# A change to a kernel

A Trainium2 kernel in Tile. Each change is traced through the code before it is run; then its result is given, and at the end why.

## The inputs

From the reference program:

~~~python
D_MODEL = 1024
BATCH = 1
SEQ = 256
DEPTH = 2
HEAD_DIM = 64
EPS = 1e-6
SWA_Q_HEADS = 8
SWA_KV_HEADS = 2
SWA_GROUP = SWA_Q_HEADS // SWA_KV_HEADS
WINDOW = 128
BLOCK = 128
SWA_WIDTH = SWA_Q_HEADS * HEAD_DIM
KV_WIDTH = SWA_KV_HEADS * HEAD_DIM
SSM_WIDTH = D_MODEL // 2
SSM_GROUP_CH = 16
SSM_GROUPS = SSM_WIDTH // SSM_GROUP_CH
SSM_STATE = 64
DT_MIN = 0.001
DT_MAX = 0.1
EVEN_IN = SWA_WIDTH + 2 * KV_WIDTH + SSM_WIDTH
EVEN_MIX = SWA_WIDTH + SSM_WIDTH
SB_HEADS = D_MODEL // HEAD_DIM
SB_WIDTH = SB_HEADS * HEAD_DIM
SB_BLOCK = 128
D_FF = -(-8 * D_MODEL // (3 * 256)) * 256
N_EVEN = (DEPTH + 1) // 2
N_ODD = DEPTH // 2
DEPTH_2 = 1
GLA_HEADS = 4
GLA_DK = 64
GLA_DV = 128
GLA_LOWRANK = 16
GLA_TAU = 16.0
GLA_CHUNK = 64
MOBA_HEADS = 8
MOBA_DH = 64
MOBA_BLOCK = 256
MOBA_TOPK = 3
MOBA_QCHUNK = 128
REL_BUCKETS = 32
REL_MAX_DIST = 128
MEM_LEN = 256
MEM_HEADS = 4
MEM_DH = 128
N_GROUPS = 4
EXPERTS_PER_GROUP = 8
N_EXPERTS = N_GROUPS * EXPERTS_PER_GROUP
def setup_inputs(seed=0):
    out = dict(first_inputs(seed))
    for name, value in second_inputs(seed + 1).items():
        if name != "x":
            out[name + "_2"] = value
    return out
def setup_inputs(seed=0):
    import zlib
    import numpy as np
    out = dict(_drawn_inputs(seed))
    spreads = {}
    factors = {'even_norm': 3.682,
     'q_norm': 5.761,
     'k_norm': 8.0,
     'sinks': 4.31,
     'ssm_a_re': 56.502,
     'ssm_c_im': 2.692,
     'ssm_b_glu': 8.0,
     'odd_norm': 2.729,
     'g_mem_2': 8.0,
     'g_mix_2': 3.109,
     'b_alpha_2': 3.601,
     'g_gla_head_2': 3.69,
     'g_cross_2': 8.0,
     'b_router_group_2': 28.896,
     'b_router_expert_2': 57.288,
     'g_final_2': 8.057,
     'g_moe_2': 8.0,
     'w_router_group_2': 2.77,
     'w_router_expert_2': 2.835}
    for name, (base, spread) in spreads.items():
        noise = np.random.default_rng([zlib.crc32(name.encode()), seed]).standard_normal(out[name].shape)
        drawn = base * np.exp(spread * noise) if base else spread * noise
        out[name] = __import__('jax').numpy.asarray(drawn.astype(out[name].dtype))
    for name, factor in factors.items():
        out[name] = (out[name] * factor).astype(out[name].dtype)
    return out
~~~

## The kernel

This version passes the check below. Parts that the changes do not touch are left out, as marked.

~~~python
import math
from contextlib import ExitStack
import numpy as np
import concourse.bass as bass
import concourse.tile as tile
from concourse import mybir
F32 = mybir.dt.float32
F32R = mybir.dt.float32r
BF16 = mybir.dt.bfloat16
I32 = mybir.dt.int32
AF = mybir.ActivationFunctionType
OP = mybir.AluOpType
AX = mybir.AxisListType
PSUM = bass.MemoryType.PSUM
P = 128
S = 256
D = 1024
EPS = 1e-6
NEG = -1e30
DFF = 2816
CAP = 64
# ... lines 22 to 37 left out
class K:
    def __init__(self, tc, a, out, stop=None):
        self.tc, self.nc, self.a, self.out, self.stop = tc, tc.nc, a, out, stop
        self.ctx = ExitStack()
        self.tg = 0
    def pool(self, name, bufs=1, ctx=None, **kw):
        if kw.get("space") != bass.MemoryType.DRAM:
            kw["reuse_waits"] = "tile"
        return (ctx or self.ctx).enter_context(self.tc.tile_pool(name=name, bufs=bufs, **kw))
    def b8_of(self, pool):
        return lambda: pool.tile([P, 2048], F32, tag="b8", name="b8")
    def b8(self, name, dt=F32):
# ... lines 50 to 52 left out
    def ps(self, name="ps"):
        return self.psum.tile([P, 512], F32, tag="ps", name=name)
# ... lines 55 to 59 left out
    def mm(self, out, lhsT, rhs, start, stop, **kw):
        self.lastmm = self.nc.tensor.matmul(out, lhsT, rhs, start=start, stop=stop, **kw).ins
# ... lines 62 to 66 left out
    def load(self, src):
        n1, n2 = src.shape[1], src.shape[2]
        w = self.wtile(n1, n2)
        self.nc.sync.dma_start(w, src)
        return w
    def wtile(self, n1, n2):
        self.nw += 1
        return self.wrot[self.nw % len(self.wrot)]().rearrange("p (a b) -> p a b", a=n1)
    def grow(self, name, nw, nh, nt, ctx=None):
        ctx = ctx or self.ctx
        keep = self.wrot, self.hrot, self.trot
# ... lines 78 to 85 left out
            self.hrot, self.nh = [lambda: pool.tile([P, 2048], F32R, tag="wh", name="wh")] * nh + self.hrot, -1
# ... lines 87 to 89 left out
        ctx = ExitStack()
        keep = self.wrot, self.hrot, self.nw, self.nh
# ... lines 92 to 94 left out
        self.wrot, self.hrot, self.nw, self.nh = self.wbase, self.hbase, -1, -1
# ... lines 96 to 126 left out
    def put_split(self, h, l, src, eng=None):
        return (self.nc.scalar.activation(h, src, AF.Copy).ins,
                (eng or self.nc.vector).tensor_tensor(l, src, h.bitcast(F32), op=OP.subtract).ins)
    def rsqrt(self, y, v, scale, pool, v2=None):
        V = self.nc.vector
# ... lines 132 to 140 left out
        V.tensor_scalar(yi, x.bitcast(I32), 1, None, op0=OP.arith_shift_right)
        V.tensor_scalar(xh, x, -0.5, None, op0=OP.mult)
        V.tensor_scalar(yi, yi, -1, 0x5F3759DF, op0=OP.mult, op1=OP.add)
        for _ in range(3):
# ... lines 145 to 151 left out
        return bass.AP(tensor=src.tensor, offset=src.offset, ap=[[0, P], [1, n]])
    def gain(self, src, q=None):
        g = self.gpool.tile([P, D], F32, tag="gain", name="gain")
        (q or self.nc.gpsimd).dma_start(g, self.bcast_row(src, D))
        return g
    def inv_rms(self, xt):
        ss = self.small.tile([P, 2], F32, tag="ss", name="ss")
        for c in range(2):
            junk = self.junkp.tile([P, 512], BF16, tag="junk", name="junk")
            self.nc.scalar.activation(junk, xt[:, c * 512:(c + 1) * 512], AF.Square, scale=1.0 / 32,
                                      accum_out=ss[:, c:c + 1])
        r = self.small.tile([P, 1], F32, tag="rstd", name="rstd")
        self.rsqrt(r, ss[:, 0:1], None, self.small, ss[:, 1:2])
        return r
    def xT_pair(self, name):
        return (self.xpool.tile([P, 8, S], F32R, tag="xTh", name=name + "h"),
                self.xpool.tile([P, 8, S], F32R, tag="xTl", name=name + "l"))
# ... lines 169 to 173 left out
    def gemm_ts(self, ps, halves, xp, cs=(0, 1)):
# ... lines 175 to 186 left out
    def ffn(self, x, i):
        nc, a = self.nc, self.a
        V = nc.vector
        wg, wu, wd = a["ffn_w_gate"][i], a["ffn_w_up"][i], a["ffn_w_down"][i]
# ... lines 191 to 196 left out
        nrm = self.norm = Norm(self, x, a["ffn_norm"][i], "fx")
        xp = nrm.xp
        yield
        with ExitStack() as ctx:
            acc = self.accs(ctx)
# ... lines 202 to 206 left out
            for j in range(n):
# ... lines 208 to 227 left out
                if 0 < j < n - 1:
                    piece = down(j - 1)
                    for t in range(2):
                        self.accumulate(acc, [piece], t, j == 1, False)
            self.nh = -1
            late = [down(n - 2), down(n - 1)]
            self.finish(x, acc, late, False)
    def ktiles(self, m):
        return [(m[0][:, k], m[1][:, k]) for k in range(m[0].shape[1])]
    def residual(self, x, acc, t, c):
        xs = x[:, t, c * 512:(c + 1) * 512]
        self.nc.vector.tensor_tensor(xs, xs, acc[t][c], op=OP.add)
    def accumulate(self, acc, pieces, t, first, last, cs=(0, 1)):
        ts = slice(t * P, (t + 1) * P)
        k = [(lhs[f], wp[f]) for lhs, wp in pieces for f in range(len(lhs))]
        for c in cs:
            cols = slice(c * 512, (c + 1) * 512)
            for i, ((lh, ll), (wh, wl)) in enumerate(k):
                self.mm3(acc[t][c], (lh[:, ts], ll[:, ts]), (wh[:, 0, cols], wl[:, 0, cols]),
                         first and i == 0, last and i == len(k) - 1)
    def out_proj(self, x, pieces, mp, skew=1, hooks=(), acc=None):
        ctx = ExitStack()
        acc = acc or self.accs(ctx)
        n = len(mp) // 2
        late = []
        for j in range(n):
# ... lines 254 to 256 left out
            if j < n - 1 - skew:
                for t in range(2):
                    self.accumulate(acc, [piece], t, j == 0, False)
            else:
                late.append(piece)
        self.finish(x, acc, late, len(late) == n)
        ctx.close()
    def finish(self, x, acc, late, first):
        self.norm = None
        self.pre_next()
        def done(t, c):
# ... lines 268 to 273 stand in the diff
        done(0, 0)
        done(0, 1)
        done(1, 0)
        self.accumulate(acc, late, 1, first, True, (1,))
        done(1, 1)
    def even(self, x):
        nc, a = self.nc, self.a
        ctx = ExitStack()
# ... lines 282 to 292 left out
        g = self.gain(a["even_norm"][0], nc.scalar)
# ... lines 294 to 297 left out
        for i in range(8):
            self.mm(warm[:, 0:P], self.ones, self.ones, True, True)
# ... lines 300 to 302 left out
        tu.append(self.load_cols(w, 1024))
        s5.load_rest()
        nrm = Norm(self, x, None, "ex", g=g)
        nrm.keep(s5.work().rearrange("p (t n) -> p t n", t=2))
        xp = nrm.xp
        for t in range(2):
            for c in range(2):
                nrm.part(t, c)
# ... lines 311 to 321 left out
        after = self.last[0]
# ... lines 323 to 333 left out
        for j in range(3):
# ... lines 335 to 344 left out
            pv = pq[j].rearrange("p (t h d) -> p t h d", t=2, d=64)
# ... lines 346 to 399 left out
        keep = self.hrot
        self.xgbuf = s5.work
# ... lines 402 to 423 left out
        ss = pool.tile([P, 2, 10], F32, tag="qss", name="qss")
        for t in range(2):
            for h in range(10):
                junk = self.junkp.tile([P, 512], BF16, tag="junk", name="junk")
# ... lines 428 to 461 left out
        self.last = self.put_split(mix[:, 0, :, ts], mix[:, 1, :, ts], o.rearrange("p (k n) -> p k n", k=4))
# ... lines 463 to 470 left out
        src = []
# ... lines 472 to 514 left out
        V = nc.vector
# ... lines 516 to 518 left out
        nrm = self.norm = Norm(self, x, a["odd_norm"][0], "ox")
        xp = nrm.xp
        yield
        ctx = ExitStack()
# ... lines 523 to 589 left out
                      acc=[[self.ps("acc") for _ in range(2)] for _ in range(2)])
        pctx.close()
        ctx.close()
    def stick(self, pp, q, k, v, mix, i):
        nc = self.nc
        V = nc.vector
# ... lines 596 to 603 left out
        nc.scalar.activation(e, e, AF.Exp, scale=-1.0)
        nc.scalar.activation(e, e, AF.Ln, bias=1.0)
        V.scalar_tensor_tensor(sp, zv, 0.0, e, op0=OP.max, op1=OP.add)
# ... lines 607 to 618 left out
        ps = z[:, 0]
        for par in range(2):
            pr = slice(64 * par, 64 * par + 64)
            hs = slice((2 * i + par) * 64, (2 * i + par) * 64 + 64)
# ... lines 623 to 625 left out
    def bias_table(self, tp, ctx):
        nc = self.nc
        bias = tp.tile([P, 8, 256], F32, name="bias")
        oh = self.b8("oh")
        val, oh = oh[0:8, 512:1024], oh[0:33, 0:512]
# ... lines 631 to 636 left out
        ps = self.pa("bt")
# ... lines 638 to 642 left out
        nc.gpsimd.dma_start(bias, bass.AP(tensor=dv.tensor, offset=dv.offset, ap=[[1, P], [512, 8], [1, 256]]))
        return bias
    def mixer(self, x):
        nc, a = self.nc, self.a
        V, G = nc.vector, nc.gpsimd
# ... lines 648 to 650 left out
        nrm = self.norm = Norm(self, x, a["g_mix_2"][0], "mx")
        xp = nrm.xp
        yield
        ctx = ExitStack()
        self.grow("m", 0, 0, 4, ctx)
        mp = self.pool("mix", 1, ctx)
# ... lines 657 to 671 left out
        pr = [self.ps("r") for _ in range(2)]
        for c in range(2):
            for j in range(2):
                self.gemm_ts(pr[j], w0[j], xp, (c,))
                if c + j == 0:
                    nrm.part(1, 1)
        r, R = nrm.both()
        Rb = R[:, None].to_broadcast([P, 2, S])
        for j in range(2):
            for t in range(2):
                nc.scalar.activation(rg[:, t, j * 256:(j + 1) * 256], pr[j][:, t * 256:(t + 1) * 256], AF.Silu,
                                     scale=r[:, t:t + 1])
        self.seg = mp.tile([P, 512], F32, name="seg")
        nc.gpsimd.memset(self.seg, 1.0)
        nc.gpsimd.memset(self.seg.rearrange("p (m c) -> p m c", c=64)[:, :, 0:1], 0.0)
        self.causal64 = mp.tile([P, 64], F32, name="causal64")
        nc.gpsimd.memset(self.causal64, 1.0)
        for g in range(2):
# ... lines 690 to 695 stand in the diff
        G.dma_start(bal, a["b_alpha_2"][0].rearrange("(f p) -> p f", p=P))
        wlr = mp.tile([P, 8, 16], F32)
        G.dma_start(wlr, w[:, 1536:1552].rearrange("(k p) n -> p k n", p=P))
        ggl = mp.tile([P, 512], F32)
        G.dma_start(ggl, bass.AP(tensor=a["g_gla_head_2"].tensor, offset=a["g_gla_head_2"].offset,
# ... lines 701 to 703 left out
        for j in range(2):
            ps = self.ps("gv")
            ts(ps, 512 + j * 256)
            for t in range(2):
                nc.scalar.activation(vg[:, t, j * 256:(j + 1) * 256], ps[:, t * 256:(t + 1) * 256], AF.Copy,
                                     scale=r[:, t:t + 1])
        for t in range(2):
            G.tensor_tensor(rg[:, t], rg[:, t], ggl, op=OP.mult)
        memn = self.mem_norm()
        next(memn)
        ps = self.ps("alr")
# ... lines 715 to 719 left out
        ps = self.ps("la")
# ... lines 721 to 724 left out
        for f in range(2):
            fs = slice(f * S, (f + 1) * S)
# ... lines 727 to 730 left out
        nc.scalar.activation(d1, d1, AF.Ln, bias=1.0)
        V.scalar_tensor_tensor(la, la, 0.0, d1, op0=OP.min, op1=OP.subtract)
        V.tensor_tensor_scan(cum, self.seg, la, 0.0, op0=OP.mult, op1=OP.add)
# ... lines 734 to 741 left out
        nc.scalar.activation(e2, d1, AF.Exp, scale=-1.0 / 16)
        nc.scalar.activation(e1, d1, AF.Exp, scale=1.0 / 16)
        nc.scalar.activation(e3, d2, AF.Exp, scale=-1.0 / 16)
        nc.scalar.activation(e4, cum, AF.Exp, scale=1.0 / 16)
        qb = self.b8("gqk").rearrange("p (i n) -> p i n", i=4)
        q, qs, ks, kl = [qb[:, i] for i in range(4)]
        V.scalar_tensor_tensor(two(q), two(psk[0]), 0.125, Rb, op0=OP.mult, op1=OP.mult)
        V.tensor_tensor(two(kr), two(psk[1]), Rb, op=OP.mult)
        V.tensor_tensor(ks, kr, e2, op=OP.mult)
        V.tensor_tensor(qs, q, e1, op=OP.mult)
        V.tensor_tensor(kl, kr, e3, op=OP.mult)
        V.tensor_tensor(q, q, e4, op=OP.mult)
        og = mp.tile([P, 2, 4, S], F32R, name="og")
        gla = self.gla(mp, q, qs, ks, kl, vg, rg, e4, og)
        bias = self.bias_table(op, octx)
# ... lines 757 to 808 left out
        keep = self.hrot
# ... lines 810 to 824 left out
        ps = self.pa("mo")
# ... lines 826 to 834 left out
        V = nc.vector
# ... lines 836 to 851 left out
        ps = self.pa("klT")
# ... lines 853 to 879 left out
        os_, sq = o[:, 0], o[:, 1]
# ... lines 881 to 900 left out
        ss = mp.tile([P, 8], F32, name="gss")
# ... lines 902 to 943 left out
    def mem(self, x):
        nc, a = self.nc, self.a
        V = nc.vector
# ... lines 947 to 951 left out
        nrm = self.norm = Norm(self, x, a["g_cross_2"][0], "cx")
        xp = nrm.xp
        yield
        self.nw = 0
        lq.append(self.load_cols(wq, 256))
        lv = [self.load_cols(wkv, 512 + j * 256) for j in range(2)]
        ctx = ExitStack()
        self.grow("ch", 0, 4, 0, ctx)
        mp = self.pool("mem", 1, ctx)
# ... lines 961 to 966 left out
        for j in range(2):
# ... lines 968 to 972 left out
            V.tensor_tensor(k[:, 2 * j:2 * j + 2], ps.rearrange("p (t n) -> p t n", t=2),
                            Rm[:, None].to_broadcast([P, 2, S]), op=OP.mult)
        wp = [[self.split(w[:, :, f * P:(f + 1) * P]) for f in range(2)] for w in lq]
        for j in range(2):
# ... lines 977 to 979 left out
            if j == 0:
                r, R = nrm.both()
            V.tensor_tensor(qT[:, 2 * j:2 * j + 2], ps.rearrange("p (t n) -> p t n", t=2),
                            R[:, None].to_broadcast([P, 2, S]), op=OP.mult)
        bp = self.b8_of(self.pool("memb", 2, ctx))
        att = [self.cross(mp, bp(), t, qT, k, v, om) for t in range(2)]
        for j in range(2):
# ... lines 987 to 991 left out
            for t in range(2):
                nc.scalar.activation(v[:, t, j * 256:(j + 1) * 256], ps[:, t * 256:(t + 1) * 256], AF.Copy,
                                     scale=rm[:, t:t + 1])
# ... lines 995 to 1001 left out
    def cross(self, pool, b, t, qT, k, v, om):
        ts = slice(t * P, (t + 1) * P)
# ... lines 1004 to 1008 left out
        yield
        ps = self.pa("co")
        for i, h in enumerate(self.parity(4)):
            for b in range(2):
                self.mm(ps[:, h * P:(h + 1) * P], v[:, b, h * P:(h + 1) * P], pT[:, b, i], b == 0, b == 1)
        self.put_split(om[:, 0, :, ts], om[:, 1, :, ts], ps.rearrange("p (k n) -> p k n", k=4))
    def first_of(self, pool, ge, seg, n):
        V = self.nc.vector
        c = pool.tile([P, 2, n], F32, name="fo_c", tag=f"fo_c{n}")
        o = pool.tile([P, 2, n], F32, name="fo_o", tag=f"fo_o{n}")
        V.tensor_tensor_scan(c.rearrange("p t n -> p (t n)"), seg[:, 0:2 * n], ge.rearrange("p t n -> p (t n)"), 0.0,
# ... lines 1020 to 1069 stand in the diff
        nc, a = self.nc, self.a
# ... lines 1071 to 1141 stand in the diff
            for t in range(2):
                for i in range(2):
                    e = 2 * p + i
                    V.tensor_scalar(ow[:, t, i * CAP:(i + 1) * CAP], io, rk[:, t, e:e + 1], Wt[:, t, e:e + 1],
                                    op0=OP.is_equal, op1=OP.mult)
            ps = self.ps("owT")
            for t in range(2):
                nc.tensor.transpose(ps[:, t * P:(t + 1) * P], ow[:, t], self.ident)
# ... lines 1150 to 1161 stand in the diff
                for c in range(2):
                    ch = [self.load(w[2 * p + i, c * 512:(c + 1) * 512, :].rearrange("(k p) n -> p k n", p=P))
                          for i in range(2)]
                    for k in range(4):
                        for i in range(2):
                            self.mm(ps[64 * i:64 * i + 64, :], xe[:, 4 * c + k, 64 * i:64 * i + 64],
# ... lines 1168 to 1217 stand in the diff
        V.tensor_copy(mi, mx)
        most = nc.values_load(mi, min_val=0, max_val=S)
        wg, wu, wd = (a[n][0] for n in ("w_exp_gate_2", "w_exp_up_2", "w_exp_down_2"))
        with tc.If(most > CAP):
# ... lines 1222 to 1228 stand in the diff
                for t in range(2):
                    for c in range(2):
# ... lines 1231 to 1251 stand in the diff
                                nc.scalar.activation(hT[:, f], hT[:, f], AF.Silu)
# ... lines 1253 to 1280 stand in the diff
    def consts(self):
        nc = self.nc
        cp = self.cpool
        self.ones = cp.tile([P, P], F32, name="ones")
        nc.vector.memset(self.ones, 1.0)
        self.ident = cp.tile([P, P], F32, name="ident")
        nc.gpsimd.memset(self.ident, 1.0)
        nc.gpsimd.affine_select(out=self.ident, in_=self.ident, pattern=[[-1, P]], compare_op=OP.is_equal,
                                fill=0.0, base=0, channel_multiplier=1)
# ... lines 1290 to 1296 stand in the diff
        a = self.a
# ... lines 1298 to 1303 stand in the diff
    def run(self):
        nc, a = self.nc, self.a
        self.cpool = self.pool("const")
        self.small = self.pool("small", 2)
        self.gpool = self.pool("gain", 1)
        self.junkp = self.pool("junk", 1)
        self.xpool = self.pool("xT", 1)
        self.nw = self.nh = self.nt = 0
        self.hold, self.low = [], None
        self.wrot, self.hrot, self.trot = [], [], []
        self.grow("a", 3, 4, 0)
        self.wbase, self.hbase, self.hbpool = self.wrot, self.hrot, self.hpool
        self.psum = self.pool("psum", 4, space=PSUM)
        x = self.cpool.tile([P, 2, D], F32, name="x")
        self.consts()
        self.nrm = self.pool("nrm", 1, side="right")
# ... lines 1320 to 1322 left out
        names = [name for name, _ in stages]
        stages = stages[:names.index(self.stop)] if self.stop in names else stages
        self.nexts = [s for _, s in stages]
# ... lines 1326 to 1330 left out
        self.trot = [self.b8_of(self.pool(f"bt{i}", 1, side="right")) for i in range(2)]
        self.xgbuf = self.trot[0]
        for _, stage in stages:
            if stage in self.nexts:
                self.pre_next()
            for _ in stage:
# ... lines 1337 to 1339 left out
                self.memctx.close()
            for t in range(2):
                nc.sync.dma_start(self.out[0, t * P:(t + 1) * P, :], x[:, t])
        self.ctx.close()
# ... lines 1344 to 1362 stand in the diff
            k.nc.scalar.activation(self.xp[0][sl], pv, AF.Copy)
        else:
            ins = k.put_split(self.xp[0][sl], self.xp[1][sl], pv)
            if self.pool is k.nrm:
                k.hold = list(ins)
    def keep(self, xg):
        self.xg, self.kept = xg, True
    def rms(self):
        k, nc, pool = self.k, self.k.nc, self.pool
        V = nc.vector
        ss = pool.tile([P, 2, 2], F32, tag="nss", name="nss")
        for t in range(2):
            for c in range(2):
                junk = k.junkp.tile([P, 512], BF16, tag="junk", name="junk")
                nc.scalar.activation(junk, self.x[:, t, c * 512:(c + 1) * 512], AF.Square, scale=1.0 / 32,
                                     accum_out=ss[:, t, c:c + 1])
        V.tensor_tensor(ss[:, :, 0], ss[:, :, 0], ss[:, :, 1], op=OP.add)
# ... lines 1380 to 1385 stand in the diff
        dg = pool.tile([P, 2, P], F32, tag="ndg", name="ndg")
        V.tensor_tensor(dg, k.ident[:, None].to_broadcast([P, 2, P]), r[:, :, None].to_broadcast([P, 2, P]),
                        op=OP.mult)
        ps = k.ps("R")
        k.mm(ps[:, 0:S], k.ones, dg.rearrange("p t n -> p (t n)"), True, True)
        R = pool.tile([P, S], F32, tag="nR", name="nR")
        nc.scalar.activation(R, ps[:, 0:S], AF.Copy)
        return R
    def both(self):
        r = self.rms()
        return r, self.spread(r)
class S5:
# ... lines 1398 to 1409 left out
    def zeros(self):
        k, G = self.k, self.nc.gpsimd
        self.T = self.fp.tile([P, 2, 16, 64], F32, name="T")
        self.Q = self.fp.tile([P, 2, 16, 5, 32], F32, name="Q")
        G.memset(self.Q.rearrange("p c s k q -> p (c s k q)"), 0.0)
# ... lines 1415 to 1417 left out
    def load_b(self):
        nc, a = self.nc, self.k.a
        self.bn = self.r0[:, 1024:1536].rearrange("p (c s q) -> p c s q", c=2, s=16)
        for c, n in enumerate(("ssm_b_re", "ssm_b_im")):
            nc.sync.dma_start(self.bn[:, c], bass.AP(tensor=a[n].tensor, offset=a[n].offset,
# ... lines 1423 to 1439 left out
    def cmul(self, out, f, y, n):
        V = self.nc.vector
        t1 = self.tp.tile([P, n, 16], F32, tag="cm1", name="cm1")
        t2 = self.tp.tile([P, n, 16], F32, tag="cm2", name="cm2")
# ... lines 1444 to 1452 left out
        V = nc.vector
# ... lines 1454 to 1456 left out
        ps = k.pa("s5p")
# ... lines 1458 to 1464 left out
        V.tensor_tensor(th, ai, dt, op=OP.mult)
        V.tensor_tensor(adt, ar, dt, op=OP.mult)
# ... lines 1467 to 1485 left out
        den, t1, t2, t3 = sm("den"), cx("t1", 2), cx("t2", 2), cx("t3")
# ... lines 1487 to 1494 left out
        V.tensor_tensor(t1, t1, t2, op=OP.add)
# ... lines 1496 to 1504 left out
        V.tensor_tensor(self.mag4, mag, mag, op=OP.mult)
        V.tensor_tensor(self.mag4, self.mag4, self.mag4, op=OP.mult)
# ... lines 1507 to 1514 left out
        V, G = nc.vector, nc.gpsimd
# ... lines 1516 to 1548 left out
        V = nc.vector
# ... lines 1550 to 1562 left out
        self.D0 = k.gpool.tile([P, D], F32, tag="gain", name="D0").rearrange("p (s a) -> p s a", s=16)
# ... lines 1564 to 1567 left out
        self.cd = cd = sp.tile([P, 2, 16, 16], F32, name="cd")
# ... lines 1569 to 1578 left out
        ps = k.pa("s5d")
# ... lines 1580 to 1584 left out
        G = nc.gpsimd
        self.KT = k.xpool.tile([P, 16, 4, 32], F32, tag="xTh", name="KT")
        self.clear = G.memset(self.KT.rearrange("p s b q -> p (s b q)"), 0.0).ins
        self.ub = self.work()
        Q, cd, d2 = self.Q, self.cd, self.d2
# ... lines 1590 to 1636 left out
        self.pv, self.H = {}, {}
    def states_in(self, j):
        pv = self.k.ps("v").rearrange("p (c t a) -> p c t a", c=2, t=4)
# ... lines 1640 to 1642 left out
        self.pv[j] = pv
    def step(self, j):
        nc, k = self.nc, self.k
        V = nc.vector
# ... lines 1647 to 1649 left out
        A, Gs, H = w8[:, 0:2], w8[:, 2], w8[:, 3]
        rot = self.T[:, :, None, 4 * j:4 * j + 4].rearrange("p i c t a -> p i c (t a)").to_broadcast([P, 2, 2, 256])
        pv = self.pv[j].rearrange("p c t a -> p c (t a)")
# ... lines 1653 to 1676 left out
        V = nc.vector
# ... lines 1678 to 1730 left out
~~~

## The check

Each version is built for the chip and then run in the instruction-level simulator with its race detector on. The run must end, and the outputs must be finite and agree with the reference within bounds. A version can fail by a data race, a semaphore race, a deadlock, NaN or inf, wrong values, a read of memory that it has not written, or a refusal by the build. The simulator fills memory that was never written with NaN and refuses most reads of bytes that still belong to an earlier tile. Tile gives a tile its slot at its first write; tiles of one tag take their slots in the order in which the code first writes them, while other ready work may be reordered; a deadlock over slots is found when the kernel is built.

## Change 1, to the kernel above

~~~diff
--- before.py
+++ after.py
@@ -268,6 +268,8 @@
             self.residual(x, acc, t, c)
             if self.norm and (t, c) != (1, 1):
                 self.norm.part(t, c)
+                if self.norm.fast:
+                    self.norm.rms_part(t, c)
         for i, piece in enumerate(late):
             self.accumulate(acc, [piece], 0, first and i == 0, i == len(late) - 1)
         self.accumulate(acc, late, 1, first, True, (0,))
@@ -690,6 +692,7 @@
             pr = slice(64 * g, 64 * g + 64)
             nc.gpsimd.affine_select(out=self.causal64[pr], in_=self.causal64[pr], pattern=[[1, 64]],
                                     compare_op=OP.is_ge, fill=0.0, base=0, channel_multiplier=-1)
+        G.tensor_tensor(self.wr, self.wr, self.gcol[:, :, None].to_broadcast([P, 8, 36]), op=OP.mult)
         wau = mp.tile([16, 256], F32)
         G.dma_start(wau, a["w_alpha_up_2"][0])
         bal = mp.tile([P, 2], F32)
@@ -1020,50 +1023,47 @@
                              op0=OP.mult, op1=OP.add)
         V.scalar_tensor_tensor(o, c, 1.0, ge, op0=OP.is_equal, op1=OP.mult)
         return o
-    def route(self, pool, lg, seg4, seg32):
+    def route(self, pool, lg, seg4, seg8):
         nc = self.nc
         V = nc.vector
         gl, el = lg[:, :, 0:4], lg[:, :, 4:36]
         def t2(name, *n):
             return pool.tile([P, 2, *n], F32, name=name)
+        def groups(m):
+            return m.rearrange("p t (g e) -> p t g e", g=4)
         def over(m, n):
-            return m[:, :, None].to_broadcast([P, 2, n])
-        gm, ngm, eg, gs = t2("gm"), t2("ngm"), t2("eg", 4), t2("gs")
+            return m[..., None].to_broadcast(list(m.shape) + [n])
+        m1, m2, gm = t2("m1", 4), t2("m2", 4), t2("gm")
+        e32, ge, em = t2("e32", 32), t2("ge", 4), t2("em", 32)
+        V.tensor_reduce(m1, groups(el), axis=AX.X, op=OP.max)
         V.tensor_reduce(gm, gl, axis=AX.X, op=OP.max)
-        ge = t2("ge", 4)
+        V.tensor_tensor(groups(e32), groups(el), over(m1, 8), op=OP.is_ge)
         V.tensor_tensor(ge, gl, over(gm, 4), op=OP.is_ge)
+        o1 = self.first_of(pool, e32, seg8, 32)
         og = self.first_of(pool, ge, seg4, 4)
-        pen = t2("pen", 4)
-        V.tensor_scalar(pen, og, 1.0, -NEG, op0=OP.subtract, op1=OP.mult)
-        em = t2("em", 32)
-        V.tensor_tensor(em.rearrange("p t (g e) -> p t g e", g=4), el.rearrange("p t (g e) -> p t g e", g=4),
-                        pen[:, :, :, None].to_broadcast([P, 2, 4, 8]), op=OP.add)
-        m1, m2, e32 = t2("m1"), t2("m2"), t2("e32", 32)
-        V.tensor_reduce(m1, em, axis=AX.X, op=OP.max)
-        V.tensor_tensor(e32, em, over(m1, 32), op=OP.is_ge)
-        o1 = self.first_of(pool, e32, seg32, 32)
-        A, Wt = t2("A", 32), t2("Wt", 32)
-        V.scalar_tensor_tensor(em, o1, 2.0 * NEG, em, op0=OP.mult, op1=OP.add)
-        V.tensor_copy(A, o1)
-        V.tensor_reduce(m2, em, axis=AX.X, op=OP.max)
-        V.tensor_tensor(e32, em, over(m2, 32), op=OP.is_ge)
-        o2 = self.first_of(pool, e32, seg32, 32)
-        V.tensor_tensor(A, A, o2, op=OP.add)
+        V.scalar_tensor_tensor(em, o1, 2.0 * NEG, el, op0=OP.mult, op1=OP.add)
+        V.tensor_reduce(m2, groups(em), axis=AX.X, op=OP.max)
+        V.tensor_tensor(groups(o1), groups(o1), over(og, 8), op=OP.mult)
+        V.tensor_tensor(groups(e32), groups(em), over(m2, 8), op=OP.is_ge)
+        o2 = self.first_of(pool, e32, seg8, 32)
+        V.tensor_tensor(groups(o2), groups(o2), over(og, 8), op=OP.mult)
+        A, Wt = pool.tile([P, 2, 32], BF16, name="A"), t2("Wt", 32)
+        V.tensor_tensor(A, o1, o2, op=OP.add)
         yield A
+        ngm, eg, gs = t2("ngm"), t2("eg", 4), t2("gs")
         V.tensor_scalar(ngm, gm, -1.0, None, op0=OP.mult)
         for t in range(2):
             nc.scalar.activation(eg[:, t], gl[:, t], AF.Exp, bias=ngm[:, t:t + 1], accum_out=gs[:, t:t + 1])
         V.reciprocal(gs, gs)
-        p2, d, w2 = t2("p2"), t2("d"), t2("w2")
+        p2, d = t2("p2", 4), t2("d", 4)
         V.tensor_tensor(p2, m2, m1, op=OP.subtract)
         nc.scalar.activation(p2, p2, AF.Exp)
         V.tensor_scalar(d, p2, 1.0, None, op0=OP.add)
         V.reciprocal(d, d)
-        V.tensor_tensor(d, d, gs, op=OP.mult)
-        V.tensor_tensor(w2, d, p2, op=OP.mult)
-        V.tensor_tensor(Wt, A, o2, op=OP.subtract)
-        V.tensor_tensor(Wt, Wt, over(d, 32), op=OP.mult)
-        V.tensor_tensor(o2, o2, over(w2, 32), op=OP.mult)
+        V.tensor_tensor(d, d, over(gs, 4), op=OP.mult)
+        V.tensor_tensor(p2, d, p2, op=OP.mult)
+        V.tensor_tensor(groups(Wt), groups(o1), over(d, 8), op=OP.mult)
+        V.tensor_tensor(groups(o2), groups(o2), over(p2, 8), op=OP.mult)
         V.tensor_tensor(Wt, Wt, o2, op=OP.add)
         yield Wt
     def moe(self, x):
@@ -1071,71 +1071,67 @@
         V = nc.vector
         wg, wu, wd = (a[n][0] for n in ("w_exp_gate_2", "w_exp_up_2", "w_exp_down_2"))
         xT = self.xpool.tile([P, 8, S], F32, tag="xTh", name="rT")
-        nrm = self.norm = Norm(self, x, a["g_moe_2"][0], None, [xT])
-        xg = self.trot[-1]().rearrange("p (t n) -> p t n", t=2)
-        nrm.keep(xg)
+        nrm = self.norm = Norm(self, x, None, None, [xT])
+        nrm.fast = True
         wr, br = self.wr, self.br
         yield
         ctx = ExitStack()
-        nw = 9
+        nw = 11
         wpool = self.pool("moew", nw, ctx)
-        rp = self.pool("moer", 2, ctx)
         mp = self.pool("moe", 1, ctx)
         b, hb = self.wbase[0], self.hbpool
-        self.wrot = ([lambda: self.xpool.tile([P, 2048], F32, tag="xTl", name="w")] + [b] * 3
-                     + [lambda: hb.tile([P, 2048], F32, tag="wh", name="w")] * 4
-                     + [lambda: wpool.tile([P, 2048], F32, tag="w", name="w")] * nw
-                     + [self.trot[0], lambda: self.xpool.tile([P, 2048], F32, tag="xTh", name="w")])
+        mw = [lambda: wpool.tile([P, 2048], F32, tag="w", name="w")] * nw
+        self.wrot = (self.trot + mw[:1] + [lambda: self.xpool.tile([P, 2048], F32, tag="xTl", name="w")] + [b] * 3
+                     + [lambda: hb.tile([P, 2048], F32, tag="wh", name="w")] * 4 + mw[1:]
+                     + [lambda: self.xpool.tile([P, 2048], F32, tag="xTh", name="w")])
         self.nw = -1
         io = mp.tile([P, CAP], F32)
-        nc.gpsimd.iota(io, pattern=[[1, CAP]], base=0, channel_multiplier=0, allow_small_or_imprecise_dtypes=True)
-        seg4 = mp.tile([P, 2, 4], F32)
-        seg32 = mp.tile([P, 2, 32], F32)
-        for q in (seg4, seg32):
+        nc.gpsimd.iota(io, pattern=[[1, CAP]], base=1, channel_multiplier=0, allow_small_or_imprecise_dtypes=True)
+        seg4 = mp.tile([P, 8], F32)
+        seg8 = mp.tile([P, 64], F32)
+        for q, n in ((seg4, 4), (seg8, 8)):
             nc.gpsimd.memset(q, 1.0)
-            nc.gpsimd.memset(q[:, :, 0:1], 0.0)
-        seg4, seg32 = [q.rearrange("p t n -> p (t n)") for q in (seg4, seg32)]
+            nc.gpsimd.memset(q.rearrange("p (m n) -> p m n", n=n)[:, :, 0:1], 0.0)
         lg = mp.tile([P, 2, 36], F32, name="lg")
         pl = [self.ps("rt") for _ in range(2)]
         for t in range(2):
             if t:
                 nrm.part(1, 1)
-                r = nrm.rms()
+                nrm.rms_part(1, 1)
             for k in range(8):
                 self.mm(pl[t][:, 0:36], xT[:, k, t * P:(t + 1) * P], wr[:, k], k == 0, k == 7)
+        r = nrm.r
         for t in range(2):
             V.scalar_tensor_tensor(lg[:, t], pl[t][:, 0:36], r[:, t:t + 1], br, op0=OP.mult, op1=OP.add)
-        routes = self.route(mp, lg, seg4, seg32)
+        routes = self.route(mp, lg, seg4, seg8)
         A = next(routes)
         ps = self.ps("rk")
-        for t in range(2):
-            self.mm(ps[:, t * 32:(t + 1) * 32], self.before, A[:, t], True, t == 0)
-        self.mm(ps[:, 32:64], self.ones, A[:, 0], False, True)
+        self.mm(ps[:, 0:64], self.before, A.rearrange("p t n -> p (t n)"), True, False)
+        self.mm(ps[:, 32:64], self.ones16, A[:, 0], False, True)
         rk = mp.tile([P, 2, 32], F32, name="rk")
         V.scalar_tensor_tensor(rk, ps[:, 0:64].rearrange("p (t n) -> p t n", t=2), 1.0, A, op0=OP.add, op1=OP.mult)
-        V.tensor_scalar(rk, rk, -1.0, None, op0=OP.add)
         pctx = ExitStack()
         acc = self.accs(pctx)
         def gather(p):
-            oh = rp.tile([P, 2, P], F32, tag="oh", name="oh")
+            oh = mp.tile([P, 2, P], F32, tag="oh", name="oh")
             for t in range(2):
                 for i in range(2):
                     e = 2 * p + i
                     V.tensor_scalar(oh[:, t, i * CAP:(i + 1) * CAP], io, rk[:, t, e:e + 1], r[:, t:t + 1],
                                     op0=OP.is_equal, op1=OP.mult)
-            xe = rp.tile([P, 8, P], F32, tag="xe", name="xe")
+            xe = mp.tile([P, 8, P], F32, tag="xe", name="xe")
             yield xe
+            n = 4 if p else 2
             for c in range(2):
                 ps = self.ps("xg")
                 for i in range(4):
                     k = 4 * c + i
                     for t in range(2):
-                        self.mm(ps[:, i * P:(i + 1) * P], xg[:, t, k * P:(k + 1) * P], oh[:, t], t == 0, t == 1)
-                pv = ps.rearrange("p (k n) -> p k n", k=4)
-                if c == 0:
-                    nc.scalar.activation(xe[:, 0:4], pv, AF.Copy)
-                else:
-                    V.tensor_copy(xe[:, 4:8], pv)
+                        self.mm(ps[:, i * P:(i + 1) * P], x[:, t, k * P:(k + 1) * P], oh[:, t], t == 0, t == 1)
+                for i in range(0, 4, n):
+                    ks = slice(4 * c + i, 4 * c + i + n)
+                    V.tensor_tensor(xe[:, ks], ps[:, i * P:(i + n) * P].rearrange("p (k n) -> p k n", k=n),
+                                    self.gcol[:, ks, None].to_broadcast([P, n, P]), op=OP.mult)
                 yield
         def scatter(p):
             ow = mp.tile([P, 2, P], F32, tag="ow", name="ow")
@@ -1150,12 +1146,15 @@
             ot = mp.tile([P, 2, P], F32, tag="ot", name="ot")
             V.tensor_copy(ot, ps[:, 0:256].rearrange("p (t n) -> p t n", t=2))
             return ot
-        gf = self.gain(a["g_final_2"])
         nxt = gather(0)
         xe = next(nxt)
         next(nxt)
         Wt = next(routes)
         for p in range(16):
+            last = p == 15
+            if last:
+                gf = self.final_gain()
+            y = self.gpool.tile([P, 2, 512], F32, tag="gain", name="y")
             hs = []
             for w in (wg, wu):
                 ps = self.ps("gu")
@@ -1168,50 +1167,82 @@
                                     ch[i][:, k], c == 0 and k == 0, c == 1 and k == 3)
                     next(nxt, None)
                 hs.append(ps)
-            s = mp.tile([P, 512], F32, tag="hs", name="hs")
+            s = y[:, 0]
             nc.scalar.activation(s, hs[0], AF.Silu)
             V.tensor_tensor(s, s, hs[1], op=OP.mult)
             ot = scatter(p)
-            if p < 15:
+            if not last:
                 nxt = gather(p + 1)
                 xe = next(nxt)
                 next(nxt)
                 next(nxt)
+            else:
+                self.tc.keep_in_program_order(nc.scalar.preload_act_table_set("sqrt_and_others"))
+                o, xo = self.wtile(2, D), self.wtile(2, D)
+                fin = Norm(self, xo, None, None, ())
             ps = self.ps("hT")
             for f in range(4):
                 nc.tensor.transpose(ps[:, f * P:(f + 1) * P], s[:, f * P:(f + 1) * P], self.ident)
             hT = mp.tile([P, 4, P], F32, tag="hT", name="hT")
             nc.scalar.activation(hT, ps.rearrange("p (f n) -> p f n", f=4), AF.Copy)
-            yp = [self.ps("y0"), self.ps("y1")]
-            for c in range(2):
-                ch = [self.load(wd[2 * p + i, c * 256:(c + 1) * 256, :].rearrange("(k p) n -> p k n", p=P))
-                      for i in range(2)]
-                for h in range(2):
-                    for k in range(2):
-                        for i in range(2):
-                            self.mm(yp[h][64 * i:64 * i + 64, :], hT[:, 2 * c + k, 64 * i:64 * i + 64],
-                                    ch[i][:, k, h * 512:(h + 1) * 512], c == 0 and k == 0, c == 1 and k == 1)
-            y = mp.tile([P, 2, 512], F32, tag="y", name="y")
-            nc.scalar.activation(y[:, 0], yp[0], AF.Copy)
-            V.tensor_copy(y[:, 1], yp[1])
-            for t in range(2):
-                for c in range(2):
-                    self.mm(acc[t][c], ot[:, t], y[:, c], p == 0, p == 15)
-        for t in range(2):
-            for c in range(2):
-                self.residual(x, acc, t, c)
+            for h in range(2):
+                cs = slice(h * 512, (h + 1) * 512)
+                ch = []
+                for i in range(2):
+                    src = wd[2 * p + i, :, cs].rearrange("(k p) n -> p k n", p=P)
+                    if last and h == 1 and i == 1:
+                        ch.append(self.wtile(4, 512))
+                        for k in range(4):
+                            nc.sync.dma_start(ch[i][:, k], src[:, k])
+                    else:
+                        ch.append(self.load(src))
+                yp = self.ps("y")
+                for k in range(4):
+                    for i in range(2):
+                        self.mm(yp[64 * i:64 * i + 64, :], hT[:, k, 64 * i:64 * i + 64], ch[i][:, k], k == 0, k == 3)
+                if h == 0 or last:
+                    nc.scalar.activation(y[:, h], yp, AF.Copy)
+                else:
+                    V.tensor_copy(y[:, h], yp)
+                for t in range(2):
+                    self.mm(acc[t][h], ot[:, t], y[:, h], p == 0, last)
+                    if last:
+                        V.tensor_tensor(xo[:, t, cs], x[:, t, cs], acc[t][h], op=OP.add)
+                        self.final(xo, gf, o, fin, t, h)
         pctx.close()
-        if not self.stop:
-            o = self.wtile(2, D)
-            self.final(x, gf, o)
-            self.spill(x, xg, nrm, r, rk, A, Wt, mp, gf, o)
+        self.spill(x, xo, nrm, r, rk, A, Wt, mp, gf, o)
         ctx.close()
-    def spill(self, x, xg, nrm, r, rk, A, Wt, mp, gf, o):
+    def final_gain(self):
+        nc = self.nc
+        w = self.wtile(2, D)
+        row = self.a["g_final_2"]
+        nc.sync.dma_start(w[0:1, 1], row.rearrange("(o n) -> o n", o=1))
+        for c in range(2):
+            cs = slice(c * 512, (c + 1) * 512)
+            ps = self.ps("gf")
+            self.mm(ps, self.ones[0:1], w[0:1, 1, cs], True, True)
+            nc.scalar.activation(w[:, 0, cs], ps, AF.Copy)
+        return w[:, 0]
+    def final(self, x, g, o, fin, t, c):
+        nc = self.nc
+        V = nc.vector
+        xs, gs, os_ = [[v[:, t, k * 512:(k + 1) * 512] if v is not g else v[:, k * 512:(k + 1) * 512]
+                        for k in range(2)] for v in (x, g, o)]
+        fin.rms_part(t, c)
+        if c == 0:
+            nc.gpsimd.tensor_tensor(os_[0], xs[0], gs[0], op=OP.mult)
+            return
+        r = fin.r[:, t:t + 1]
+        V.scalar_tensor_tensor(os_[1], xs[1], r, gs[1], op0=OP.mult, op1=OP.mult)
+        nc.scalar.activation(os_[0], os_[0], AF.Copy, scale=r)
+        for k in range(2):
+            nc.sync.dma_start(self.out[0, t * P:(t + 1) * P, k * 512:(k + 1) * 512], os_[k])
+    def spill(self, x, xo, nrm, r, rk, A, Wt, mp, gf, o):
         nc, a, tc = self.nc, self.a, self.tc
         V = nc.vector
         ps = self.ps("cnt")
         for t in range(2):
-            self.mm(ps[0:1, 0:32], self.ones[:, 0:1], A[:, t], t == 0, t == 1)
+            self.mm(ps[0:1, 0:32], self.ones16[:, 0:1], A[:, t], t == 0, t == 1)
         mx = mp.tile([1, 1], F32)
         mi = mp.tile([1, 1], I32)
         V.tensor_reduce(mx, ps[0:1, 0:32], axis=AX.X, op=OP.max)
@@ -1222,7 +1253,7 @@
             with tc.tile_pool(name="spd", bufs=1, space=bass.MemoryType.DRAM) as dp:
                 dw = dp.tile([P, 2, 32], F32, name="dw")
                 wv = mp.tile([P, 2, 32], F32, name="wv")
-                V.scalar_tensor_tensor(wv, rk, float(CAP), Wt, op0=OP.is_ge, op1=OP.mult)
+                V.scalar_tensor_tensor(wv, rk, float(CAP), Wt, op0=OP.is_gt, op1=OP.mult)
                 nc.sync.dma_start(dw, wv)
                 R = nrm.spread(r)
                 xT = self.wtile(8, S)
@@ -1231,21 +1262,25 @@
                         ps = self.ps("spT")
                         for i in range(4):
                             k = 4 * c + i
-                            nc.tensor.transpose(ps[:, i * P:(i + 1) * P], xg[:, t, k * P:(k + 1) * P], self.ident)
-                        nc.scalar.activation(xT[:, 4 * c:4 * c + 4, t * P:(t + 1) * P],
-                                             ps.rearrange("p (k n) -> p k n", k=4), AF.Copy)
+                            nc.tensor.transpose(ps[:, i * P:(i + 1) * P], x[:, t, k * P:(k + 1) * P], self.ident)
+                        ks = slice(4 * c, 4 * c + 4)
+                        V.tensor_tensor(xT[:, ks, t * P:(t + 1) * P], ps.rearrange("p (k n) -> p k n", k=4),
+                                        self.gcol[:, ks, None].to_broadcast([P, 4, P]), op=OP.mult)
                 hT = self.wtile(8, S)
                 hT, up = hT[:, 0:4], hT[:, 4]
+                cg = [self.wtile(4, 512) for _ in range(2)]
+                cd = [self.wtile(2, D) for _ in range(2)]
                 with tc.For_i(0, 32) as e:
                     we = mp.tile([P, 2, 1], F32, name="we")
                     nc.sync.dma_start(we, dw[:, :, bass.ds(e, 1)])
                     for i, w in enumerate((wg, wu)):
-                        ch = [self.load(w[bass.ds(e, 1), c * 512:(c + 1) * 512, :]
-                                        .rearrange("o (k p) n -> p (o k) n", p=P)) for c in range(2)]
+                        for c in range(2):
+                            nc.sync.dma_start(cg[c], w[bass.ds(e, 1), c * 512:(c + 1) * 512, :]
+                                              .rearrange("o (k p) n -> p (o k) n", p=P))
                         for f in range(4):
                             ps = self.ps("spg")
                             for k in range(8):
-                                self.mm(ps[:, 0:S], ch[k // 4][:, k % 4, f * P:(f + 1) * P], xT[:, k],
+                                self.mm(ps[:, 0:S], cg[k // 4][:, k % 4, f * P:(f + 1) * P], xT[:, k],
                                         k == 0, k == 7)
                             if i == 0:
                                 V.tensor_tensor(hT[:, f], ps[:, 0:S], R, op=OP.mult)
@@ -1253,28 +1288,21 @@
                             else:
                                 V.tensor_tensor(up, ps[:, 0:S], R, op=OP.mult)
                                 V.tensor_tensor(hT[:, f], hT[:, f], up, op=OP.mult)
-                    ch = [self.load(wd[bass.ds(e, 1), c * 256:(c + 1) * 256, :]
-                                    .rearrange("o (k p) n -> p (o k) n", p=P)) for c in range(2)]
+                    for c in range(2):
+                        nc.sync.dma_start(cd[c], wd[bass.ds(e, 1), c * 256:(c + 1) * 256, :]
+                                          .rearrange("o (k p) n -> p (o k) n", p=P))
                     for t in range(2):
                         for c in range(2):
                             y = self.ps("spy")
                             for f in range(4):
                                 self.mm(y, hT[:, f, t * P:(t + 1) * P],
-                                        ch[f // 2][:, f % 2, c * 512:(c + 1) * 512], f == 0, f == 3)
-                            xs = x[:, t, c * 512:(c + 1) * 512]
+                                        cd[f // 2][:, f % 2, c * 512:(c + 1) * 512], f == 0, f == 3)
+                            xs = xo[:, t, c * 512:(c + 1) * 512]
                             V.scalar_tensor_tensor(xs, y, we[:, t], xs, op0=OP.mult, op1=OP.add)
-                self.final(x, gf, o)
-    def final(self, x, g, o):
-        nc = self.nc
-        V = nc.vector
-        for t in range(2):
-            for c in range(2):
-                cs = slice(c * 512, (c + 1) * 512)
-                V.tensor_tensor(o[:, t, cs], x[:, t, cs], g[:, cs], op=OP.mult)
-            r = self.inv_rms(x[:, t])
-            nc.scalar.activation(o[:, t, 0:512], o[:, t, 0:512], AF.Copy, scale=r)
-            V.tensor_scalar(o[:, t, 512:], o[:, t, 512:], r, None, op0=OP.mult)
-            nc.sync.dma_start(self.out[0, t * P:(t + 1) * P, :], o[:, t])
+                fin = Norm(self, xo, None, None, ())
+                for t in range(2):
+                    for c in range(2):
+                        self.final(xo, gf, o, fin, t, c)
     def lazy(self, f, *a):
         yield
         f(*a)
@@ -1290,7 +1318,9 @@
     def late_consts(self):
         nc = self.nc
         cp = self.pool("late", side="right")
-        self.before = cp.tile([P, P], F32, name="before")
+        self.ones16 = cp.tile([P, P], BF16, name="ones16")
+        nc.gpsimd.memset(self.ones16, 1.0)
+        self.before = cp.tile([P, P], BF16, name="before")
         nc.gpsimd.memset(self.before, 1.0)
         nc.gpsimd.affine_select(out=self.before, in_=self.before, pattern=[[1, P]], compare_op=OP.is_gt,
                                 fill=0.0, base=0, channel_multiplier=-1)
@@ -1298,6 +1328,8 @@
         self.wr = cp.tile([P, 8, 36], F32, name="wr")
         nc.gpsimd.dma_start(self.wr[:, :, 0:4], a["w_router_group_2"][0].rearrange("(k p) n -> p k n", p=P))
         nc.gpsimd.dma_start(self.wr[:, :, 4:36], a["w_router_expert_2"][0].rearrange("(k p) n -> p k n", p=P))
+        self.gcol = cp.tile([P, 8], F32, name="gcol")
+        nc.gpsimd.dma_start(self.gcol, a["g_moe_2"][0].rearrange("(k p) -> p k", p=P))
         self.br = cp.tile([P, 36], F32, name="br")
         nc.gpsimd.dma_start(self.br[:, 0:4], self.bcast_row(a["b_router_group_2"][0], 4))
         nc.gpsimd.dma_start(self.br[:, 4:36], self.bcast_row(a["b_router_expert_2"][0], 32))
@@ -1344,19 +1376,21 @@
 class Norm:
     def __init__(self, k, x, g_row, name, xp=None, g=None, pool=None):
         self.k, self.x, self.pool = k, x, pool or k.nrm
-        self.g = k.gain(g_row) if g is None else g
+        self.g = k.gain(g_row) if g is None and g_row is not None else g
         self.xp = k.xT_pair(name) if xp is None else xp
         self.xg, self.kept = None, False
+        self.r, self.q, self.fast = None, [None, None], False
     def part(self, t, c):
         k = self.k
         cs = slice(c * 512, (c + 1) * 512)
-        if self.xg is None or (t, c) == (1, 1) and not self.kept:
-            self.xg = k.xgbuf().rearrange("p (t n) -> p t n", t=2)
         if self.g is not None:
+            if self.xg is None or (t, c) == (1, 1) and not self.kept:
+                self.xg = k.xgbuf().rearrange("p (t n) -> p t n", t=2)
             k.nc.vector.tensor_tensor(self.xg[:, t, cs], self.x[:, t, cs], self.g[:, cs], op=OP.mult)
+        xg = self.x if self.xg is None else self.xg
         ps = k.ps("psT")
         for i in range(4):
-            k.nc.tensor.transpose(ps[:, i * P:(i + 1) * P], self.xg[:, t, (4 * c + i) * P:(4 * c + i + 1) * P], k.ident)
+            k.nc.tensor.transpose(ps[:, i * P:(i + 1) * P], xg[:, t, (4 * c + i) * P:(4 * c + i + 1) * P], k.ident)
         sl = (slice(None), slice(4 * c, 4 * c + 4), slice(t * P, (t + 1) * P))
         pv = ps.rearrange("p (k n) -> p k n", k=4)
         if len(self.xp) == 1:
@@ -1380,6 +1414,24 @@
         r = pool.tile([P, 2], F32, tag="nr", name="nr")
         k.rsqrt(r, ss[:, :, 0], 1.0, pool)
         return r
+    def rms_part(self, t, c):
+        k, nc, pool = self.k, self.k.nc, self.pool
+        V = nc.vector
+        if self.r is None:
+            self.r = pool.tile([P, 2], F32, tag="nr", name="nr")
+        ss, y, v, u = (pool.tile([P, 1], F32, tag=f"q{n}{t}", name=f"q{n}{t}") for n in "syvu") if c == 0 else self.q[t]
+        self.q[t] = ss, y, v, u
+        junk = k.junkp.tile([P, 512], BF16, tag="junk", name="junk")
+        nc.scalar.activation(junk, self.x[:, t, c * 512:(c + 1) * 512], AF.Square, scale=1.0 / 32,
+                             accum_out=(ss, y)[c])
+        if c == 0:
+            V.tensor_scalar(ss, ss, EPS, None, op0=OP.add)
+            return
+        nc.scalar.activation(u, y, AF.Sqrt, bias=ss)
+        V.tensor_scalar(v, y, ss, -0.5, op0=OP.add, op1=OP.mult)
+        V.reciprocal(y, u)
+        V.tensor_scalar(u, y, y, v, op0=OP.mult, op1=OP.mult)
+        V.scalar_tensor_tensor(self.r[:, t:t + 1], u, 1.5, y, op0=OP.add, op1=OP.mult)
     def spread(self, r):
         k, nc, pool = self.k, self.k.nc, self.pool
         V = nc.vector
~~~

### Trace

1. Hunks in order.
 - `finish`: adds `norm.rms_part(t, c)` when `norm.fast`.
 - `mixer`: a GpSimd multiply of `self.wr` by `self.gcol`, in place.
 - `route`: the per-group maxima `m1`, `m2` become [P,2,4]; `seg32` becomes `seg8`; `A` becomes BF16; the copy of `o1` into `A` goes.
 - `moe`: no gain tile and no `xg`; pool `moew` 9 to 11 slots; `moer` (2 bufs) gone, with `oh` and `xe` now in `mp` (1 buf); `io` starts at 1; rank matmuls use BF16; `y` takes tag `gain`; the down projection goes by halves, with `final` called inside the last trip.
 - `final_gain`, `final`, `spill`: new row broadcast by matmul, output per half, preallocated `cg`, `cd`.
 - `late_consts`: `ones16`, BF16 `before`, `gcol`.
 - `Norm`: optional gain; new `rms_part` with tags `q{n}{t}`.

2. `finish` and `rms_part`. `done(t, c)` adds the residual to x, then `part`, then `rms_part`. For c == 0 the four tiles `ss, y, v, u` are made, and `accum_out=(ss, y)[c]` writes `ss`, then EPS is added. For c == 1 `y` is accumulated, `u` = sqrt(y + ss) and `v` = -0.5(y + ss). Then y = 1/u, and `u` = y·y·v = -0.5·(ms)·y². `r` = (u + 1.5)·y is one Newton step of 1/sqrt. Are all four written before being read? Yes: `ss` and `y` by the accumulators, `u` by the Sqrt, `v` by the tensor_scalar. (1,1) is skipped in `finish` and run in `moe` as `nrm.rms_part(1, 1)`, which finds `self.q[1]` set by (1,0). `r` is allocated once and written per column. This closes.

3. `wr` and `gcol`. Both are filled by GpSimd DMAs in `late_consts`, and the multiply in `mixer` uses `self.gcol[:, :, None].to_broadcast([P, 8, 36])`. `wr[p, k]` holds row k·128 + p and `gcol[p, k]` holds gain k·128 + p, since both use `(k p)`. The router then sees x instead of x·g, with g folded into the weight; both are SBUF operands, legal on GpSimd. Whether `late_consts` runs before `mixer` is decided in lines left out.

4. Segment masks. `seg4` is [P,8], viewed as (2, 4), with zeros at 0 and 4. `seg8` is [P,64], viewed as (8, 8), with zeros at 0, 8, ..., 56. `first_of` reads `seg[:, 0:2 * n]`: 8 for n = 4, 64 for n = 32. Each scan restarts at each group, so `o1` marks the first maximum in each of four groups per token half. Shapes close.

5. Route arithmetic. `over(m1, 8)` is [P,2,4,1] broadcast to [P,2,4,8], matching `groups(el)`. `em` = o1·2·NEG + el pushes the winners out before `o1` is multiplied by `og`; `m2` is the group's second value. After masking by `og`, `o1` and `o2` each have one 1 per token. d = gs/(1 + p2), then p2 = d·p2, both per group. The values match the old formula for the chosen group.

6. Slots in `route`. Which memory does `first_of` use? `c = pool.tile([P, 2, n], F32, name="fo_c", tag=f"fo_c{n}")` and `o = pool.tile([P, 2, n], F32, name="fo_o", tag=f"fo_o{n}")`. The pool passed is `mp`, made by `mp = self.pool("moe", 1, ctx)`, so each tag has one slot.
 - `o1 = self.first_of(pool, e32, seg8, 32)` takes the only `fo_o32` slot at its first write.
 - `og` uses n = 4, so tag `fo_o4`: no conflict.
 - `o2 = self.first_of(pool, e32, seg8, 32)` asks for `fo_o32` again. Its first write is `V.scalar_tensor_tensor(o, c, 1.0, ge, ...)`, which needs the slot free, hence every access of `o1` done.

7. Does `o1` still have accesses after that write? In the previous version `V.tensor_copy(A, o1)` stood before the second `first_of`, and afterwards only `A` and `o2` were used (`V.tensor_tensor(A, A, o2, ...)`, `Wt` from A minus o2), so the slot was free in time. The new code has `V.tensor_tensor(A, o1, o2, op=OP.add)` after it, and later, past `yield A`, `V.tensor_tensor(groups(Wt), groups(o1), over(d, 8), op=OP.mult)`.
 The release of `o1` therefore depends on the instruction making `A`. That instruction reads `o2`; `o2` needs its first write; that write needs the slot held by `o1`. The cycle is closed on every schedule.

8. Could something break the cycle? Could `o2` be given another slot? The tag is computed from n = 32 both times and `bufs` is 1 for `moe`; `self.pool` passes `bufs` straight to `tile_pool` and adds only `reuse_waits`. Reordering cannot help, as the dependence runs through data: `A` needs both tiles live together. Does `fo_c32` suffer too? No: the first `c` is last read inside its own call. The shared slot is the whole problem, and it stands.

9. Gather buffers. `oh` and `xe` now have one slot each. In the body, `nxt = gather(p + 1)` comes after the gate and up matmuls that read the old `xe`, so trip 0's `xe` is finished with when trip 1's is first written by its tensor_tensor; `oh` of trip 1 waits on trip 0's gather matmuls. No cycle.

10. Rank. `mm(ps[:, 0:64], before, A, True, False)` then `mm(ps[:, 32:64], ones16, A[:, 0], False, True)`. The Trainium skill says that a matmul without the first flag adds where the written bit is set; the first matmul set columns 0 to 63, so the second adds. Ones and zeros are exact in BF16, sums are FP32. rk = (rank + 1)·A, zero where not chosen, and `io` now runs 1..64, so zero never matches; `is_gt` CAP in `spill` agrees with the one-based rank.

11. Down projection. `yp` has 8 matmuls per half; `i` = 0 and 1 write partitions 0–63 and 64–127, separate quadrants, so each `k == 0` start clears only its own half. `y` with tag `gain` is [P,1024] FP32, the size of a gain tile, and the gain row of the final norm sits in a weight slot through `final_gain`. No second fault shows here.

12. Weighing. Steps 6 to 8 give a certain fault: `o1` and `o2` need one slot at once, before any output exists, and a deadlock over slots is found when the kernel is built. The other places close or rest on omitted lines. The expected first failure is a slot deadlock on tag `fo_o32`.

Verdict before the run: it deadlocks (chance of passing: 4 in 100).

### Result

The version deadlocked.

~~~text
DeadlockException: Deadlock detected!
Tile b8_9721 (needed by I-9722, InstDMACopy from kernel.py::70) is waiting for a slot of tag 'b8' (without tag= or offset=, a tile's tag is its name) of pool 'bt1' (bufs=1); all of that tag's slots are held by b8_9472.
Tile b8_9719 (needed by I-9720, InstDMACopy from kernel.py::70) is waiting for a slot of tag 'b8' (without tag= or offset=, a tile's tag is its name) of pool 'bt0' (bufs=1); all of that tag's slots are held by b8_9470.
Tile w_9739 (needed by I-9740, InstDMACopy from kernel.py::70) is waiting for a slot of tag 'xTl' of pool 'xT' (bufs=1); all of that tag's slots are held by w_9495.
Tile w_9749 (needed by I-9750, InstDMACopy from kernel.py::70) is waiting for a slot of tag 'w' (without tag= or offset=, a tile's tag is its name) of pool 'aw' (bufs=3); all of that tag's slots are held by w_9506, w_9508, w_9518.
Tile w_9764 (needed by I-9765, InstDMACopy from kernel.py::70) is waiting for a slot of tag 'wh' of pool 'ah' (bufs=4); all of that tag's slots are held by w_9520, w_9575, w_9577, w_9591.
Tile fo_o_9414 (needed by I-9416, InstTensorScalarPtr from kernel.py::1024) is waiting for a slot of tag 'fo_o32' of pool 'moe' (bufs=1); all of that tag's slots are held by fo_o_9402.
Tile w_9737 (needed by I-9738, InstDMACopy from kernel.py::70) is waiting for a slot of tag 'w' (without tag= or offset=, a tile's tag is its name) of pool 'moew' (bufs=11); all of that tag's slots are held by w_9493, w_9593, w_9609, w_9611, w_9621, w_9623, w_9634, w_9636, w_9646, w_9648, w_9703.
Tile w_9904 (needed by I-9905, InstDMACopy from kernel.py::70) is waiting for a slot of tag 'xTh' of pool 'xT' (bufs=1); all of that tag's slots are held by w_9705.
If the tiles on a line above must be live at the same time, raise bufs= for their tag or give some of them another tag.
  line 1779, in kernel: with tile.TileContext(nc) as tc:
~~~

## Trying a fix

Steps 6 and 7: `fo_o_9414` is `o2`, and `fo_o_9402` is `o1`, holding the one `fo_o32` slot of `moe` past `A`. `o2` needs storage without a new slot. Likewise `fin.r` requests `nr` while `nrm.r` stays live for `spread(r)`; mend both.

~~~diff
--- before.py
+++ after.py
@@ -1016,8 +1016,9 @@
                 self.mm(ps[:, h * P:(h + 1) * P], v[:, b, h * P:(h + 1) * P], pT[:, b, i], b == 0, b == 1)
         self.put_split(om[:, 0, :, ts], om[:, 1, :, ts], ps.rearrange("p (k n) -> p k n", k=4))
-    def first_of(self, pool, ge, seg, n):
+    def first_of(self, pool, ge, seg, n, o=None):
         V = self.nc.vector
         c = pool.tile([P, 2, n], F32, name="fo_c", tag=f"fo_c{n}")
-        o = pool.tile([P, 2, n], F32, name="fo_o", tag=f"fo_o{n}")
+        if o is None:
+            o = pool.tile([P, 2, n], F32, name="fo_o", tag=f"fo_o{n}")
         V.tensor_tensor_scan(c.rearrange("p t n -> p (t n)"), seg[:, 0:2 * n], ge.rearrange("p t n -> p (t n)"), 0.0,
                              op0=OP.mult, op1=OP.add)
@@ -1046,5 +1047,5 @@
         V.tensor_tensor(groups(o1), groups(o1), over(og, 8), op=OP.mult)
         V.tensor_tensor(groups(e32), groups(em), over(m2, 8), op=OP.is_ge)
-        o2 = self.first_of(pool, e32, seg8, 32)
+        o2 = self.first_of(pool, e32, seg8, 32, e32)
         V.tensor_tensor(groups(o2), groups(o2), over(og, 8), op=OP.mult)
         A, Wt = pool.tile([P, 2, 32], BF16, name="A"), t2("Wt", 32)
@@ -1181,4 +1182,5 @@
                 o, xo = self.wtile(2, D), self.wtile(2, D)
                 fin = Norm(self, xo, None, None, ())
+                fin.r = mp.tile([P, 2], F32, name="fr")
             ps = self.ps("hT")
             for f in range(4):
@@ -1301,4 +1303,5 @@
                             V.scalar_tensor_tensor(xs, y, we[:, t], xs, op0=OP.mult, op1=OP.add)
                 fin = Norm(self, xo, None, None, ())
+                fin.r = r
                 for t in range(2):
                     for c in range(2):
~~~

`o2` now overwrites `e32` after the scan has read it, element on element, so `o1` may live on. `fr` gives the final norm its own two floats, and `spill` rewrites `r` only after `spread(r)`. The new space is eight bytes of data per partition. Remaining risks are an exhausted SBUF total, or a slot or numerical fault later in the last trip that the early deadlock hid. A pass is more likely than not. Chance of passing: 70 in 100.

The patched version passed the check.

The pass confirms that `o2` may overwrite `e32` in place while `o1` stays live; the patched version was not run on a chip. The patch cures the slot cycle and keeps the change whole. "without a new slot" is too narrow: a separate tag would also have given `o2` storage. No run tested the `fin.r` lines alone, so their need is unproven. In `spill`, `fin.r = r` makes the new root wait for `spread(r)`, which stands earlier anyway.

## Why change 1 failed

Two tiles that must be live together need separate storage. With one slot per tag, the first write of the second waits for every access of the first. That comes from Tile's slot handling. In the earlier kernel `V.tensor_copy(A, o1)` ended the life of `o1` before the second `first_of` call, so one slot served both.

The same rule covers `fin.r` and `nrm.r`, though no run showed that pair alone.

On a chip. The build stops while the instructions are being ordered, so no program exists and nothing reaches a chip.

The trace in hindsight. Steps 6 to 8 decided it and hold.

Step 11's "No second fault shows here" and step 12's "The other places close" overlook a place in printed lines. `fin = Norm(self, xo, None, None, ())` defaults to `k.nrm`, made by `self.nrm = self.pool("nrm", 1, side="right")`. So `fin.r` shares the one slot of tag "nr" with `nrm.r`, which `spill` reads later through `nrm.spread(r)`. The final norm of the last trip would wait for that read, while the read stands inside an `If` that comes after the final norm and updates the `xo` that this norm must read first. That is likely a second slot cycle. It was never run alone, and the message does not name it. The patched version gives the first `fin.r` a tile in `mp` and lets the one in `spill` reuse `r`.

Step 3's order of `late_consts` rested on left-out lines. The patched version was built, and that settles the order: `self.gcol` is made only in `late_consts`, so a `mixer` that read it earlier would have failed in the build.

To carry over. When a rewrite drops a copy and keeps using the result of a helper that allocates by size under a one-slot tag, list every later read of the first result against the first write of the next one. Do the same for a second object of a class that shares a pool's tags.
